# A change to a kernel

A Trainium2 kernel in raw Bass. Each change is traced through the code before it is run; then its result is given, and at the end why.

## The inputs

From the reference program:

~~~python
D_MODEL = 1024
BATCH = 1
SEQ = 256
DEPTH = 1
HEAD_DIM = 64
BLK = 128
A_GROUPS = ((128, 1), (512, 4), (2048, 16))
A_HEADS = 4
B_Q_HEADS = 8
B_KV_HEADS = 2
B_WINDOW = 128
C_HEADS = 4
N_BRANCH = 3
NUM_BUCKETS = 32
MAX_DISTANCE = max(w for w, _ in A_GROUPS)
D_FF = 4 * D_MODEL
CONV_WIDTH = 3
EPS = 1e-6
A_WIDTH = A_HEADS * HEAD_DIM
B_WIDTH = B_Q_HEADS * HEAD_DIM
C_WIDTH = C_HEADS * HEAD_DIM
B_GROUP = B_Q_HEADS // B_KV_HEADS
N_A_GROUP_HEADS = len(A_GROUPS) * A_HEADS
N_BIAS_HEADS = N_A_GROUP_HEADS + B_Q_HEADS
A_QKV_COLS = 3 * N_A_GROUP_HEADS * HEAD_DIM
B_Q_COLS = B_WIDTH
B_KV_COLS = 2 * B_KV_HEADS * HEAD_DIM
C_QKV_COLS = 3 * C_WIDTH
GATE_COLS = N_BRANCH * D_MODEL
OFF_B_Q = A_QKV_COLS
OFF_B_KV = OFF_B_Q + B_Q_COLS
OFF_C = OFF_B_KV + B_KV_COLS
OFF_GATE = OFF_C + C_QKV_COLS
IN_COLS = OFF_GATE + GATE_COLS
SCALE = HEAD_DIM ** -0.5
DEPTH_2 = 2
NA_HEADS = 8
GQA_Q_HEADS = 8
GQA_KV_HEADS = 2
GRID_W = 64
NA_WIN_ROWS = 8
NA_WIN_COLS = 16
def setup_inputs(seed=0):
    out = dict(first_inputs(seed))
    for name, value in second_inputs(seed + 1).items():
        if name != "x":
            out[name + "_2"] = value
    return out
def setup_inputs(seed=0):
    import zlib
    import numpy as np
    out = dict(_drawn_inputs(seed))
    spreads = {}
    factors = {'sinks': 4.972,
     'conv_b': 3.249,
     'norm_mix_2': 8.0,
     'gate_bias_2': 8.0,
     'qk_norm_2': 8.0,
     'na_rpb_2': 6.713,
     'swa_sink_2': 8.0,
     'norm_ffn_2': 8.0}
    for name, (base, spread) in spreads.items():
        noise = np.random.default_rng([zlib.crc32(name.encode()), seed]).standard_normal(out[name].shape)
        drawn = base * np.exp(spread * noise) if base else spread * noise
        out[name] = __import__('jax').numpy.asarray(drawn.astype(out[name].dtype))
    for name, factor in factors.items():
        out[name] = (out[name] * factor).astype(out[name].dtype)
    return out
~~~

## The kernel

This version passes the check below. Parts that the changes do not touch are left out, as marked.

~~~python
from contextlib import ExitStack, contextmanager
import numpy as np
import concourse.bass as bass
from concourse import mybir
F32 = mybir.dt.float32
F32R = mybir.dt.float32r
BF16 = mybir.dt.bfloat16
U32 = mybir.dt.uint32
ACT = mybir.ActivationFunctionType
ALU = mybir.AluOpType
AX = mybir.AxisListType
P = 128
D = 1024
S = 256
TT = S // P
KC = D // P
HD = 64
SCALE = HD ** -0.5
EPS = 1e-6
NEG = -1e30
LOWEST = -3.0e38
GC = 256
GW = KC * GC
HW = GW // 2
HC = KC // 2
SLOTS = 3
IN_QKV, IN_GATE, BR, WO = 15, 12, 4, 4
FF_BLOCKS = 32
TOK_1 = (6, 7, 8, 14)
G_GATE = IN_QKV
G_BR = IN_QKV + IN_GATE
G_WO = G_BR + BR
G_FF = G_WO + WO
G_LAYER = G_FF + FF_BLOCKS + FF_BLOCKS // 2
L_PROJ, L_GATE, L_PQ = 9, 8, 8
LG_GATE = L_PROJ
LG_BR = LG_GATE + L_GATE
LG_WO = LG_BR + BR
LG_PQ = LG_WO + WO
L_GROUPS = LG_PQ + L_PQ
LAYERS = 2
GROUPS = G_LAYER + LAYERS * L_GROUPS
HALVES, L_HALVES = 2 * GROUPS, 2 * L_GROUPS
F_HALF, L_HALF = 2 * G_FF, 2 * G_LAYER
F_BODY = 6
assert L_HALVES % SLOTS == 0 and F_BODY % SLOTS == 0
A_H, A_G, B_H, C_H = 4, 3, 8, 4
VAR = 4
EW = 384
NB_BUCKETS = 32
WO_ORDER = [(0, 0), (1, 0), (0, 1), (1, 1)] + [(g, h) for g in range(2, WO) for h in range(2)]
WO_HALVES = [2 * g + h for g, h in WO_ORDER]
NQ = 8
QK_HEADS = 3 * NQ + 2
QKW = QK_HEADS * HD
EARLY = 2
ROWS = 4
GRID_W = 64
# ... lines 59 to 63 left out
TOPK = 16
# ... lines 65 to 67 left out
RING = SETS * SET
# ... lines 69 to 72 left out
C_ID, C_TURN, C_BM, C_NB, C_NA, C_SW, C_COS, C_SIN, C_IOTA, C_END = np.cumsum(
# ... lines 74 to 99 left out
        before = self.base + self.n
# ... lines 101 to 107 left out
def build(nc, x_in, wstream, consts, onehot, relb, par1, par2, rpb, experts, out):
    ctx = ExitStack()
    with ctx:
        def sb(name, shape, dt=F32):
            return ctx.enter_context(nc.sbuf_tensor(name, shape, dt))
        def sem(name):
            return ctx.enter_context(nc.semaphore(name))
# ... lines 115 to 120 left out
        CONST = sb("consts", [P, C_END])
# ... lines 122 to 128 left out
        ps = ctx.enter_context(nc.psum_tensor("ps", [P, 8 * 512], F32))
        na_rows = nc.dram_tensor("na_rows", [LAYERS, P, NQ, NA_KK * GRID_W], F32).ap()
        scratch = nc.dram_tensor("bias_rows", [20, VAR * EW], F32).ap()
        def carve(region, at, *shape):
            n = int(np.prod(shape))
            v = region[:, at:at + n]
            if len(shape) > 1:
                names = "abcd"[:len(shape)]
                v = v.rearrange(f"p ({' '.join(names)}) -> p {' '.join(names)}",
                                **dict(zip(names, shape)))
            return v, at + n
        ident = CONST[:, C_ID:C_ID + P]
        turn = CONST[:, C_TURN:C_TURN + P]
        before = CONST[:, C_BM:C_BM + S]
# ... lines 143 to 170 left out
        erow, _ = carve(work, 0, VAR * EW)
        ohot, _ = carve(work, 2056, VAR * EW)
        relb_sb, _ = carve(work, 2056 + VAR * EW, 20)
# ... lines 174 to 176 left out
        va, b0 = carve(arena, b0, TT, NQ * HD)
# ... lines 178 to 180 left out
        qksq = [carve(work, at, TT, (h1 - h0) * HD)[0] for at, (h0, h1) in zip((2560, 8208), QK_PARTS)]
# ... lines 182 to 195 left out
        negm, sums, rsum = ([SMALL[:, at + 8 * turn:at + 8 * turn + 8] for turn in range(2)] for at in (224, 240, 256))
# ... lines 197 to 202 left out
        DIAG, _ = carve(arena, c0 + 5 * TOPK, RING, P)
        junk = HN
        def bank(b, n=1):
            return ps[:, b * 512:(b + n) * 512]
# ... lines 207 to 226 left out
        low_scores, llow_scores = sem("low_scores"), sem("layer_low_scores")
        scores_ready, logits_ready, probs_ready = sem("scores_ready"), sem("logits_ready"), sem("probs_ready")
        pT_ready, pT_taken = sem("pT_ready"), sem("pT_taken")
        lscores_ready, llogits_ready, lprobs_ready = sem("layer_scores_ready"), sem("layer_logits_ready"), sem("layer_probs_ready")
        lpT_ready, lpT_taken = sem("layer_pT_ready"), sem("layer_pT_taken")
# ... lines 232 to 265 left out
        def norm_act(act, nm, src, l, ready=None, between=None, rows=False, first=0, one=None):
            for t in range(TT):
                if t and between:
                    between()
                if ready is not None:
                    act.wait_ge(x_ready, ready + t + 1)
                ins = nc.scalar.activation(junk[:, t, first:], src(t)[:, first:], ACT.Square, accum_out=ssq[:, t:t + 1])
# ... lines 273 to 280 left out
        def norm_dve_rstd(dve, nm, l, split=None):
            if split is not None:
# ... lines 283 to 286 left out
            if split is not None:
# ... lines 288 to 293 left out
        def norm_dve_pre(dve, nm, l, gain_fm, gain_tok, first=None, at=0, split=None):
            norm_dve_rstd(dve, nm, l, split)
            if gain_tok is None:
# ... lines 297 to 301 left out
            if first is not None:
                split_lo(dve, first, at)
            for b in range(4):
                dve.wait_ge(nm.hi, 4 * l + b + 1)
                if gain_fm is None:
                    ins = nc.vector.tensor_tensor(two(FL, b), bank(b), two(FH, b), ALU.subtract)
                else:
                    for c in (2 * b, 2 * b + 1):
                        ins = nc.vector.scalar_tensor_tensor(out=FL[:, c, :], in0=ps[:, c * S:(c + 1) * S], scalar=gain_fm[:, c:c + 1],
                                                             in1=FH[:, c, :], op0=ALU.mult, op1=ALU.subtract)
                ins.then_inc(nm.hT, 1)
            if first is not None:
                for n in range(first + 1, first + SLOTS):
                    split_lo(dve, n, at)
        def norm_act_hi(act, nm, l, gain_fm, first=None, at=0):
            if first is not None:
                split_hi(act, first, at)
            for b in range(4):
                act.wait_ge(nm.xp, 4 * l + b + 1)
                if gain_fm is None:
                    ins = nc.scalar.activation(two(FH, b), bank(b), ACT.Copy)
                else:
                    for c in (2 * b, 2 * b + 1):
                        ins = nc.scalar.activation(FH[:, c, :], ps[:, c * S:(c + 1) * S], ACT.Copy, scale=gain_fm[:, c:c + 1])
                ins.then_inc(nm.hi, 1)
            if first is not None:
                for n in range(first + 1, first + SLOTS):
                    split_hi(act, n, at)
        def keep_warm(pe, turns, b=4):
            with pe.Fori(0, turns):
                for _ in range(4):
                    nc.tensor.matmul(bank(b), ZERO[:, 0:P], ZERO[:, :], start=True, stop=True)
        def norm_pe(pe, nm, l):
            pe.wait_ge(nm.hn, l * TT + TT)
            for b in range(4):
                for c in (2 * b, 2 * b + 1):
                    for t in range(TT):
                        ins = nc.tensor.transpose(ps[:, c * S + t * P:c * S + (t + 1) * P],
# ... lines 340 to 352 left out
        def ff_result(t):
            return ps[:, t * D:(t + 1) * D]
        def split_hi(act, n, at=0):
            per = 0 if isinstance(at, int) else at.landed
            base = 0 if isinstance(at, int) else at.halves
            act.wait_ge(w_landed[n % SLOTS], per + 16 * (n // SLOTS + 1))
            if n >= SLOTS:
                act.wait_ge(half_done, base + n - SLOTS + 1)
            nc.scalar.activation(WH[:, n % SLOTS, :], W[:, n % SLOTS, :], ACT.Copy).then_inc(w_hi, 1)
        def split_lo(dve, n, at=0):
            base = 0 if isinstance(at, int) else at.halves
            dve.wait_ge(w_hi, base + n + 1)
            nc.vector.tensor_tensor(WL[:, n % SLOTS, :], W[:, n % SLOTS, :], WH[:, n % SLOTS, :], ALU.subtract).then_inc(w_lo, 1)
        def split_pe(pe, n, at=0):
            base = 0 if isinstance(at, int) else at.halves
            pe.wait_ge(w_lo, base + n + 1)
            return WH[:, n % SLOTS, :], WL[:, n % SLOTS, :]
        class At:
            def __init__(self, i, halves):
                self.halves, self.landed = i * halves, i * (16 * halves // SLOTS)
        def product(out, stat, mov, start, stop):
            nc.tensor.matmul(out, stat[0], mov[0], start=start, stop=False)
            nc.tensor.matmul(out, stat[0], mov[1], start=False, stop=False)
            return nc.tensor.matmul(out, stat[1], mov[0], start=False, stop=stop)
        def cols(pair, at, n):
            return tuple(x[:, at:at + n] for x in pair)
        def feat(c, at, n):
            return FH[:, c, at:at + n], FL[:, c, at:at + n]
        def group_fm(pe, g, b, at=0, parts=(range(KC),), also=None, done=0):
            for h in range(2):
                w = split_pe(pe, 2 * g + h, at)
                for j, chunks in enumerate(parts):
                    if j == 0 and h < done:
                        continue
                    for c in chunks:
                        if also and h == 0:
                            also(c)
                        ins = product(ps[:, (b + j) * 512 + h * S:(b + j) * 512 + (h + 1) * S], cols(w, c * P, P), feat(c, 0, S),
                                      c == chunks[0], c == chunks[-1])
                ins.then_inc(half_done, 1)
        def half_tok(pe, n, b, h, at=0, also=None):
            if h == 0:
                nc.tensor.matmul(bank(b), ZERO[:, 0:P], ZERO[:, :], start=True, stop=False)
            w = split_pe(pe, n, at)
            for t in range(TT):
                for c in range(h * HC, (h + 1) * HC):
                    if also and t == 0:
                        also(c)
                    ins = product(ps[:, b * 512 + t * GC:b * 512 + (t + 1) * GC], feat(c, t * P, P), cols(w, c % HC * GC, GC),
                                  False, c == KC - 1 and t == TT - 1)
            ins.then_inc(half_done, 1)
        def group_tok(pe, g, b, at=0, also=None):
            for h in range(2):
                half_tok(pe, 2 * g + h, b, h, at, also)
        class Attn:
# ... lines 408 to 414 stand in the diff
                self.kind, self.bias, self.sink = kind, bias, sink
                self.n = len(rows)
                self.wide = width + (sink is not None)
                self.blocks = self.n * width // P
                self.copies = -(-self.blocks // 4)
                self.fills = self.copies + 1
                self.values = fill + self.copies
# ... lines 422 to 443 stand in the diff
                n = fill + f
                if n >= 2:
                    pe.wait_ge(A.pTt, l * A.fills + n - 1)
                for j, src in enumerate(sources[4 * f:4 * f + 4]):
                    ins = nc.tensor.transpose(ps[:, (4 + n % 2) * 512 + j * P:(4 + n % 2) * 512 + (j + 1) * P], src, ident)
                ins.then_inc(A.pTr, 1)
        def transposed_dve(dve, A, fill, count, dst, l, fills=None):
            for f in fills or range(-(-count // 4)):
                n, m = fill + f, min(4, count - 4 * f)
                dve.wait_ge(A.pTr, l * A.fills + n + 1)
                nc.vector.tensor_copy(dst[:, 4 * f * P:(4 * f + m) * P], ps[:, (4 + n % 2) * 512:(4 + n % 2) * 512 + m * P]).then_inc(A.pTt, 1)
        def probs_pe(pe, A, b, fills, l=0):
            per = b.width // P
            pe.wait_ge(A.probs, l * A.batches + b.at + 1)
            transposes_pe(pe, A, b.fill, [b.L[:, r, k * P:(k + 1) * P] for r in range(b.n) for k in range(per)], l, fills)
        def values_pe(pe, A, b, l=0):
            per = b.width // P
            pe.wait_ge(A.pTt, l * A.fills + b.fill + b.copies)
            out = bank(4 + b.values % 2)
            for r, (_, vals) in enumerate(b.rows):
                for k, v in enumerate(vals):
                    ins = nc.tensor.matmul(out[:, r * HD:(r + 1) * HD], PT[:, r * per + k, :], v,
                                           start=k == 0, stop=k == per - 1)
            ins.then_inc(A.pTr, 1)
        def logits_dve(dve, ch, A, b, l=0):
            if b.sink is not None:
                ch.step(nc.vector.tensor_copy(b.L[:, :, b.width:], b.sink.unsqueeze(2)))
            dve.wait_ge(A.scores, l * A.batches + b.at + 1)
            src, dst, bias = b.ps, b.L[:, :, 0:b.width], b.bias
            if len(bias.shape) == 3 and bias.shape[1] != b.n:
                src = ps[:, 0:b.n * b.width].rearrange("p (n w) -> p n w", n=bias.shape[1])
                dst = LG[b.turn][:, 0:b.n * b.width].rearrange("p (n w) -> p n w", n=bias.shape[1])
            ch.link(nc.vector.scalar_tensor_tensor(out=dst, in0=src, scalar=SCALE, in1=bias,
                                                   op0=ALU.mult, op1=ALU.add))
            nc.vector.tensor_reduce(negm[b.turn][:, 0:b.n], b.L, AX.X, ALU.max, negate=True).then_inc(A.logits, 1)
        def probs_act(act, A, b, half, l=0):
            if half == 0:
                act.wait_ge(A.logits, l * A.batches + b.at + 1)
            for r in range(half * b.n // 2, (half + 1) * b.n // 2):
                ins = nc.scalar.activation(b.L[:, r, :], b.L[:, r, :], ACT.Exp, bias=negm[b.turn][:, r:r + 1],
                                           accum_out=sums[b.turn][:, r:r + 1])
            if half:
                ins.then_inc(A.probs, 1)
        def probs_dve(dve, ch, A, b, fills, l=0):
            transposed_dve(dve, A, b.fill, b.blocks, PT.rearrange("p k n -> p (k n)"), l, fills)
            if b.kind == "softmax" and fills[0] == 0:
                ch.step(nc.vector.reciprocal(rsum[b.turn][:, 0:b.n], sums[b.turn][:, 0:b.n]))
        def heads_dve(dve, ch, A, b, l=0):
            n = b.values
            dve.wait_ge(A.pTr, l * A.fills + n + 1)
            dst, src = O[:, b.q, b.col:b.col + b.n * HD], bank(4 + n % 2)[:, 0:b.n * HD]
            if b.kind == "softmax":
                ch.sync()
                nc.vector.tensor_tensor(dst.rearrange("p (n d) -> p n d", n=b.n), src.rearrange("p (n d) -> p n d", n=b.n),
                                        view(rsum[b.turn], [1, b.n], [0, HD]), ALU.mult).then_inc(A.pTt, 1)
# ... lines 499 to 501 left out
        def stick_act(act, A, b):
            act.wait_ge(A.scores, b.at + 1)
            n = b.n * b.width
            nc.scalar.activation(beta[b.turn][:, 0:n], ps[:, 0:n], ACT.Sigmoid, scale=SCALE)
            nc.scalar.activation(keeps[:, b.turn, 0:n], ps[:, 0:n], ACT.Sigmoid, scale=-SCALE).then_inc(A.logits, 1)
        def stick_dve(dve, ch, A, b):
# ... lines 508 to 512 left out
            dve.wait_ge(A.logits, b.at + 1)
            k3 = keeps[:, b.turn, 0:n].rearrange("p (n w) -> p n w", n=b.n)
# ... lines 515 to 520 left out
            b3 = beta[b.turn][:, 0:n].rearrange("p (n w) -> p n w", n=b.n)
# ... lines 522 to 524 left out
        def heads_first(batches):
            batches[-2].values += EARLY
            batches[-1].fill += EARLY
            batches[-1].values += EARLY
        def heads_parts(eng, A, fill, l, fills):
            for f in fills:
                n = fill + f
                src = bank(6 + f if f < EARLY else 4 + n % 2)
                if eng is nc.scalar:
                    eng.wait_ge(A.pTr, l * A.fills + n + 1)
# ... lines 535 to 538 left out
        def turn_heads(pe, A, fill, l, fills):
            tiles = [O[:, t, c * P:(c + 1) * P] for c in range(KC) for t in range(TT)]
            if fills[0] >= EARLY:
                transposes_pe(pe, A, fill, tiles, l, fills)
                return
            for f in fills:
                for j, src in enumerate(tiles[4 * f:4 * f + 4]):
                    ins = nc.tensor.transpose(ps[:, (6 + f) * 512 + j * P:(6 + f) * 512 + (j + 1) * P], src, ident)
                ins.then_inc(A.pTr, 1)
        def early_heads_pe(pe, A, b, taken, l=0):
            pe.wait_ge(*taken)
            pe.wait_ge(A.pTt, l * A.fills + b.fill)
            turn_heads(pe, A, b.fill + b.copies, l, range(EARLY))
        def early_branch_pe(pe, A, b, g0, chunks, l=0, at=0):
            pe.wait_ge(A.pTt, l * A.fills + b.fill + b.copies + EARLY)
            for h in range(2):
                first_branch(pe, 2 * g0 + h, 0, h, chunks, at)
        def first_branch(pe, n, b, h, chunks, at):
            w = split_pe(pe, n, at)
            for c in chunks:
                product(ps[:, b * 512 + h * S:b * 512 + (h + 1) * S], cols(w, c * P, P), feat(c, 0, S), c == chunks[0], c == chunks[-1])
        def branches_pe(pe, A, fill, g0, parts, l=0, at=0):
            pe.wait_ge(A.pTt, l * A.fills + fill + EARLY)
            turn_heads(pe, A, fill, l, range(EARLY, 4))
            first_branch(pe, 2 * g0 + 2, 3, 0, parts[0], at)
            pe.wait_ge(A.pTt, l * A.fills + fill + 4)
            for g in range(BR):
                if g >= 2:
                    pe.wait_ge(br_taken, g - 1 if isinstance(l, int) else l * BR + BR + g - 1)
                group_fm(pe, g0 + g, 3 * (g % 2), at, parts=parts, done=(2, 1, 0, 0)[g])
        def merge_act(act, A, fill, g0, l=0, at=0):
            heads_parts(nc.scalar, A, fill, l, range(EARLY, 4))
            last = 2 * (g0 + BR) - 1
            for n in range(2 * g0, last):
                split_hi(act, n + SLOTS, at)
            act.wait_ge(half_done, (0 if isinstance(at, int) else at.halves) + last + 1)
            for g in range(BR):
                if g == BR - 1:
                    split_hi(act, last + SLOTS, at)
                act.wait_ge(merged, g + 1 if isinstance(l, int) else l * BR + BR + g + 1)
                nc.scalar.activation(two(FH, g), two(MT, g), ACT.Copy).then_inc(mt_hi, 1)
        def merge_dve(dve, ch, A, fill, g0, n_br, gates, l=0, at=0):
            heads_parts(nc.vector, A, fill, l, range(EARLY, 4))
            dve.wait_ge(*gates)
            done = 0 if isinstance(l, int) else l * BR + BR
            def merge(g):
                base = 0 if isinstance(at, int) else at.halves
                dve.wait_ge(half_done, base + 2 * (g0 + g) + 2)
                b = 3 * (g % 2)
                dst = two(MT, g)
                tmp = PT.rearrange("p k n -> p (k n)")[:, (g % 2) * 1024:(g % 2) * 1024 + (n_br - 1) * 512]
                for j in range(n_br):
                    ins = nc.vector.tensor_tensor(dst if j == 0 else tmp[:, (j - 1) * 512:j * 512], bank(b + j),
                                                  two(GT[:, KC * j:KC * (j + 1), :], g), ALU.mult)
                    if j < n_br - 1:
                        ch.step(ins)
                ins.then_inc(br_taken, 1)
                dve.wait_ge(br_taken, done + g + 1)
                ch.sync()
                for j in range(1, n_br):
                    ins = nc.vector.tensor_tensor(dst, dst, tmp[:, (j - 1) * 512:j * 512], ALU.add)
                    if j < n_br - 1:
                        ch.link(ins)
                ins.then_inc(merged, 1)
            def lower(g):
                dve.wait_ge(mt_hi, done + g + 1)
                nc.vector.tensor_tensor(two(FL, g), two(MT, g), two(FH, g), ALU.subtract).then_inc(mt_lo, 1)
            for g in range(BR):
                split_lo(dve, 2 * (g0 + g) + SLOTS, at)
                if g < BR - 1:
                    split_lo(dve, 2 * (g0 + g) + 1 + SLOTS, at)
                else:
                    for e in range(BR - 1):
                        lower(e)
                merge(g)
            split_lo(dve, 2 * (g0 + BR) - 1 + SLOTS, at)
            lower(BR - 1)
        def wo_pe(pe, gates, g0, l=0, at=0):
            done = 0 if isinstance(l, int) else l * BR + BR
            for n, (g, h) in enumerate(WO_ORDER):
                if g < 2:
                    pe.wait_ge(*gates)
                elif h == 0:
                    pe.wait_ge(wo_taken, g - 1 if isinstance(l, int) else l * (WO - 1) + WO + g - 1)
                half_tok(pe, 2 * g0 + n, 6 + g % 2, h, at,
# ... lines 624 to 630 stand in the diff
        def add1(**kw):
            batches1.append(Batch(len(batches1), sum(b.fills for b in batches1), **kw))
        def half(tile3, c, h, sl):
            return tile3[HD * h:HD * (h + 1), c, sl]
        def rows_a(heads, q):
            rows = []
            for h in heads:
                hs = [(g * A_H + h) for g in range(A_G)]
                rows.append(([(half(aqT, j // 2, j % 2, slice(q * P, (q + 1) * P)),
                               half(akT, j // 2, j % 2, slice(0, (q + 1) * P))) for j in hs],
                             [av[:, k, j * HD:(j + 1) * HD] for j in hs for k in range(q + 1)]))
            return rows
        a_blocks = biasA.rearrange("p h g w -> p (h g) w")
        add1(rows=rows_a(range(4), 0), width=3 * P, q=0, col=0, kind="softmax", bias=a_blocks[:, :, P:S])
        for h in (0, 2):
            add1(rows=rows_a((h, h + 1), 1), width=3 * S, q=1, col=h * HD, kind="softmax",
                 bias=a_blocks[:, 3 * h:3 * h + 6, :])
        for q in range(TT):
            rows = [([(half(bqT, h % 4, h // 4, slice(q * P, (q + 1) * P)),
                       bkT[HD * (h // 4):HD * (h // 4 + 1), 0:(q + 1) * P])],
                     [bv[:, k, HD * (h // 4):HD * (h // 4 + 1)] for k in range(q + 1)]) for h in range(B_H)]
            add1(rows=rows, width=(q + 1) * P, q=q, col=A_H * HD, kind="softmax",
                 bias=biasB[:, :, (1 - q) * P:S], sink=PAR[:, P_SK:P_SK + B_H])
        for q in range(TT):
            rows = [([(half(cqT, h // 2, h % 2, slice(q * P, (q + 1) * P)),
                       half(ckT, h // 2, h % 2, slice(0, (q + 1) * P)))],
                     [cv[:, k, h * HD:(h + 1) * HD] for k in range(q + 1)]) for h in range(C_H)]
# ... lines 658 to 663 stand in the diff
            order = []
            for b in batches[1:]:
                order += [("S", b)] + ([("V", batches[b.at - 2])] if b.at > 1 else []) + turned(batches[b.at - 1])
            return order
        def last_steps(batches):
            b, last = batches[-2:]
            return [("O", b), ("V", b), ("T", last, range(last.copies)), ("P", b), ("V", last)]
        order1 = ["G"] * 9 + ["B", "G", ("S", batches1[0]), "G", "G"] + attention(batches1)
        order1 += ["G"] * (IN_QKV + IN_GATE - order1.count("G")) + last_steps(batches1)
        assert order1.count("G") == IN_QKV + IN_GATE
        QK_FILLS = (4, 3)
        qk_fill = (0, QK_FILLS[0])
        batches2 = []
        for kind in range(2):
            for q in range(TT):
                rows = []
                for h in range(NQ):
                    if kind == 0:
                        c, k, part = h // 2, 4 + h // 2, h % 2
                        vals = [va[:, t, h * HD:(h + 1) * HD] for t in range(TT)]
                    else:
                        c, k, part = 8 + h % 4, 12, h // 4
                        vals = [vb[:, t, HD * part:HD * (part + 1)] for t in range(TT)]
                    rows.append(([(half(qkT, c, part, slice(q * P, (q + 1) * P)), half(qkT, k, part, slice(0, S)))], vals))
                if kind == 0:
                    bias, sink = naB[:, :, (2 - 2 * q) * GRID_W:(2 - 2 * q) * GRID_W + S], None
                else:
                    bias = view(CONST[:, C_SW + q * S:C_SW + q * S + S], [0, NQ], [1, S])
                    sink = PAR[:, Q_SK:Q_SK + NQ]
                batches2.append(Batch(len(batches2), sum(QK_FILLS) + sum(b.fills for b in batches2), rows=rows, width=S, q=q,
                                      col=kind * NQ * HD, kind="softmax", bias=bias, sink=sink))
# ... lines 695 to 701 stand in the diff
        assert order2.count("G") == L_PROJ + L_GATE
        N2 = L_PROJ + L_GATE + L_PQ
        block = ctx.enter_context(nc.Block())
        @block.sync
        def _(sp):
            sp.dma_start(X[:, :, :], x_in.rearrange("(t p) d -> p t d", p=P)).then_inc(x_loaded, 16)
            sp.dma_start(CONST[:, :], consts).then_inc(const_loaded, 16)
            for n in range(SLOTS):
                sp.dma_start(W[:, n, :], wstream[n]).then_inc(w_landed[n], 16)
            whole = (HALVES - SLOTS) // SLOTS
            with sp.Fori(0, whole) as k:
                for s in range(SLOTS):
                    sp.wait_ge(w_lo, k * SLOTS + s + 1)
                    sp.dma_start(W[:, s, :], wstream[k * SLOTS + SLOTS + s]).then_inc(w_landed[s], 16)
            for n in range(SLOTS + whole * SLOTS, HALVES):
                sp.wait_ge(w_lo, n - SLOTS + 1)
                sp.dma_start(W[:, n % SLOTS, :], wstream[n]).then_inc(w_landed[n % SLOTS], 16)
            sp.wait_ge(x_ready, 2 * TT + 3 * LAYERS)
            sp.dma_start(out.rearrange("(t p) d -> p t d", p=P), X[:, :, :]).then_inc(out_stored, 16)
            sp.wait_ge(out_stored, 16)
        @block.gpsimd
        def _(pool):
            nc.gpsimd.memset(ZERO[:, :], 0.0)
            nc.gpsimd.memset(lbase, 0.0).then_inc(zeroed, 1)
            for l in range(LAYERS):
                for r in range(2):
                    for h in range(NQ):
                        pool.wait_ge(half_done, F_HALF + 2 + 2 * ((l * 2 + r) * NQ + h))
                        at = ((l * NQ + h) * RPB_R + 5 - r) * GRID_W * RPB_PAD + GRID_W - 1
                        pool.dma_start(na_rows[l, r * GRID_W:(r + 1) * GRID_W, h, :].rearrange("p (k n) -> p k n", k=NA_KK),
                                       bass.AP(tensor=rpb.tensor, offset=at, ap=[[RPB_PAD - 1, GRID_W], [GRID_W * RPB_PAD, NA_KK], [1, GRID_W]])).then_inc(na_stored, 16)
            pool.wait_ge(const_loaded, 16)
            with pool.Fori(0, LAYERS) as l:
                wait_alone(pool, qk_normed, l + 1, pool_passed)
                q4 = QK[:, :, 2 * NQ * HD:].rearrange("p t (h s d) -> p t h s d", s=2, d=32)
                x1, x2 = q4[:, :, :, 0, :], q4[:, :, :, 1, :]
                cos = view(CONST[:, C_COS:C_COS + 1], [32, TT], [0, 10], [1, 32])
                sin = view(CONST[:, C_SIN:C_SIN + 1], [32, TT], [0, 10], [1, 32])
                r4 = [rots[j // 2][:, j % 2, :].rearrange("p (t h d) -> p t h d", t=TT, h=10) for j in range(4)]
                for j, (a, c) in enumerate(((x1, cos), (x2, sin), (x1, sin), (x2, cos))):
                    nc.gpsimd.tensor_tensor(r4[j], a, c, ALU.mult).then_inc(turned_parts, 1)
                wait_alone(pool, turned_parts, l * 4 + 4, pool_passed)
                nc.gpsimd.tensor_tensor(x1, r4[0], r4[1], ALU.subtract).then_inc(qk_ready, 1)
                nc.gpsimd.tensor_tensor(x2, r4[2], r4[3], ALU.add).then_inc(qk_ready, 1)
                with pool.Fori(0, STEPS // 2) as i:
                    for b in range(2):
                        wait_alone(pool, routed, l * ROUTES + i * 2 + b + 1, pool_passed)
                        for c in range(PASSES):
                            use = l * USES + i * (2 * PASSES) + b * PASSES + c
                            for q in range(SETS):
                                if (b, c, q) == (0, 0, 1):
                                    for n in range(L_HALF + L_HALVES - SLOTS, L_HALF + L_HALVES):
                                        wait_alone(pool, w_landed[n % SLOTS], At(l, L_HALVES).landed + 16 * (n // SLOTS + 1), pool_passed)
# ... lines 755 to 760 left out
        def _(pe):
# ... lines 762 to 774 left out
            for what in order1:
                if what == "G":
# ... lines 777 to 779 left out
                    if g == 11:
                        b = (6 + g % 2) * 512
                        for h in range(2):
                            w = split_pe(pe, 2 * g + h)
                            for t in range(h * TT + 1 - h):
                                for c in range(KC):
                                    out = ps[:, b:b + S] if h == 0 else ps[:, b + S + t * P:b + S + (t + 1) * P]
                                    k = feat(c, 0, S) if h == 0 else feat(c, t * P, P)
                                    stat, mov = (cols(w, c * P, P), k) if h == 0 else (k, cols(w, c * P, P))
                                    ins = product(out, stat, mov, c == 0, c == KC - 1)
# ... lines 790 to 795 left out
                elif what == "B":
                    pe.wait_ge(bias_loaded, 64)
                    for n in range(BIAS_FILLS):
                        if n >= 4:
                            pe.wait_ge(bias_taken, n - 3)
                        nc.tensor.matmul(bank(n % 4), turn, hank[:, n * 512:(n + 1) * 512], start=True, stop=True).then_inc(bias_turned, 1)
                    pe.wait_ge(bias_taken, BIAS_FILLS)
                elif what[0] == "S":
                    b = what[1]
                    pe.wait_ge(proj_taken, 9 if b.at < 3 else 12 if b.at < 5 else 15)
                    scores_pe(pe, AT1, b)
                elif what[0] == "T":
                    probs_pe(pe, AT1, what[1], what[2])
                elif what[0] == "O":
                    early_heads_pe(pe, AT1, what[1], (proj_taken, IN_QKV + IN_GATE))
                elif what[0] == "P":
                    early_branch_pe(pe, AT1, what[1], G_BR, PARTS1[0])
                else:
                    values_pe(pe, AT1, what[1])
            branches_pe(pe, AT1, fill_o1, G_BR, PARTS1)
# ... lines 816 to 818 left out
            def down(n, at, gated, last):
                for j in range(2):
                    pe.wait_ge(ff_gated, gated + j + 1)
                    w = split_pe(pe, n + j, at)
                    for t in range(TT):
                        for h in range(2):
                            ins = product(bank(2 * t + h), cols((FGH[:, j, :], FGL[:, j, :]), t * P, P), cols(w, h * 512, 512),
                                          False, last and j == 1)
# ... lines 827 to 839 left out
            with pe.Fori(0, LAYERS) as l:
# ... lines 841 to 844 left out
                for what in order2:
# ... lines 846 to 851 left out
                    elif what[0] == "Q":
                        part = what[1]
                        h0, h1 = QK_PARTS[part]
                        pe.wait_ge(qk_ready, l * 3 + 2 * part + 1)
                        transposes_pe(pe, AT2, qk_fill[part], [QK[:, t, c * P:(c + 1) * P] for c in range(h0 // 2, h1 // 2) for t in range(TT)],
                                      l, what[2])
                    elif what[0] == "S":
                        part = what[1].at // TT
                        pe.wait_ge(lpT_taken, l * L_FILLS + qk_fill[part] + QK_FILLS[part])
                        scores_pe(pe, AT2, what[1], l)
                    elif what[0] == "T":
                        pe.wait_ge(lproj_taken, l * N2 + L_PROJ)
                        probs_pe(pe, AT2, what[1], what[2], l)
                    elif what[0] == "O":
                        early_heads_pe(pe, AT2, what[1], (lproj_taken, l * N2 + L_PROJ + L_GATE), l)
                    elif what[0] == "P":
                        early_branch_pe(pe, AT2, what[1], G_LAYER + LG_BR, PARTS2[0], l, at)
                    else:
                        values_pe(pe, AT2, what[1], l)
                branches_pe(pe, AT2, fill_o2, G_LAYER + LG_BR, PARTS2, l, at)
# ... lines 872 to 874 left out
                def key_scores(h):
# ... lines 876 to 878 left out
                    for t in range(TT):
                        for s in range(2):
                            ins = nc.tensor.matmul(ps[:, (4 + h % 2) * 512 + (t * 2 + s) * NKEY:(4 + h % 2) * 512 + (t * 2 + s + 1) * NKEY],
# ... lines 882 to 908 left out
        def _(act):
# ... lines 910 to 922 left out
            norm_act_hi(act, n_attn, 0, PAR[:, P_G1:P_G1 + KC], first=0)
# ... lines 924 to 957 left out
            for what in order1:
                if what == "G":
                    split_hi(act, 2 * g + SLOTS)
                    if due:
                        probs_act(act, AT1, *due.pop(0))
# ... lines 963 to 967 left out
                elif what[0] == "S":
                    for b, half in due:
                        probs_act(act, AT1, b, half)
                    due = []
                    stick_act(act, AT1, what[1])
                elif what[0] == "O":
                    heads_parts(nc.scalar, AT1, what[1].fill + what[1].copies, 0, range(EARLY))
            gates_act(3 * KC, (proj_taken, IN_QKV + IN_GATE))
            merge_act(act, AT1, fill_o1, G_BR)
# ... lines 977 to 981 left out
            norm_act(act, n_post, unnormed, 0, first=EARLY_D)
            norm_act(act, n_ffn, stream, 0, ready=0, rows=True)
            norm_act_hi(act, n_ffn, 0, PAR[:, P_G2:P_G2 + KC])
            def ff_init_act(j, cvw, done):
                act.wait_ge(half_done, done)
# ... lines 987 to 1003 left out
            with act.Fori(0, FF_BLOCKS // 2 - 1) as i:
                at = At(i, F_BODY)
                split_hi(act, F_HALF + 6, at)
                for j in range(2):
# ... lines 1008 to 1011 left out
                    ff_init_act(j, taps, at.halves + F_HALF + 6 + 2 * j)
# ... lines 1013 to 1019 left out
            with act.Fori(0, LAYERS) as l:
# ... lines 1021 to 1028 left out
                norm_act_hi(act, n_mix, l, PAR[:, Q_G:Q_G + KC], first=L_HALF, at=at)
                def take2(g):
                    act.wait_ge(half_done, at.halves + L_HALF + 2 * g + 2)
# ... lines 1032 to 1044 left out
                    for part, last in enumerate((3, 6)):
                        h0, h1 = QK_PARTS[part]
                        if g == last:
                            act.wait_ge(lproj_taken, l * N2 + last + 1)
                            nc.scalar.activation(qksq[part], QK[:, :, h0 * HD:h1 * HD], ACT.Square).then_inc(qksq_ready, 1)
                        elif g == last + 1:
                            act.wait_ge(qkvar_ready, l * 2 + part + 1)
                            nc.scalar.activation(hrstd[part], hssq[part], ACT.Sqrt).then_inc(qkstd_ready, 1)
                g, due = 0, []
                for what in order2:
                    if what == "G":
                        split_hi(act, L_HALF + 2 * g + SLOTS, at)
                        if due:
                            probs_act(act, AT2, *due.pop(0), l)
# ... lines 1059 to 1063 left out
                    elif what[0] == "O":
                        heads_parts(nc.scalar, AT2, what[1].fill + what[1].copies, l, range(EARLY))
                gates_act(2 * KC, (lproj_taken, l * N2 + L_PROJ + L_GATE))
                merge_act(act, AT2, fill_o2, G_LAYER + LG_BR, l, at)
# ... lines 1068 to 1072 left out
                norm_act(act, n_peer, stream, l, first=EARLY_D)
# ... lines 1074 to 1081 left out
                for j in range(L_PQ):
# ... lines 1083 to 1085 left out
                    act.wait_ge(half_done, at.halves + L_HALF + 2 * (LG_PQ + j) + 2)
# ... lines 1087 to 1115 left out
        def _(dve):
            ch = Chain(dve, dve_step)
            dve.wait_ge(x_loaded, 16)
            norm_dve_pre(dve, n_attn, 0, PAR[:, P_G1:P_G1 + KC], None, first=0)
# ... lines 1120 to 1128 left out
            for what in order1:
# ... lines 1130 to 1133 left out
                if what == "G":
# ... lines 1135 to 1137 left out
                    if stick:
                        stick_dve(dve, ch, AT1, stick)
# ... lines 1140 to 1142 left out
                elif what[0] == "T":
                    probs_dve(dve, ch, AT1, what[1], what[2])
                elif what[0] == "V":
                    heads_dve(dve, ch, AT1, what[1])
                elif what[0] == "O":
                    heads_parts(nc.vector, AT1, what[1].fill + what[1].copies, 0, range(EARLY))
                elif what[0] == "P":
                    pass
                elif what[1].kind == "softmax":
                    logits_dve(dve, ch, AT1, what[1])
                else:
                    stick = what[1]
            merge_dve(dve, ch, AT1, fill_o1, G_BR, 3, (gates_on, 1))
# ... lines 1156 to 1197 left out
            with ch.loop(FF_BLOCKS // 2 - 1, 4) as i:
# ... lines 1199 to 1208 left out
                for j in range(2):
                    dve.wait_ge(half_done, at.halves + F_HALF + 9 + j)
# ... lines 1211 to 1219 left out
            with dve.Fori(0, LAYERS) as l:
                dve.wait_ge(x_ready, l * 3 + 2 * TT)
                at = At(l, L_HALVES)
                norm_dve_pre(dve, n_mix, l, PAR[:, Q_G:Q_G + KC], None, first=L_HALF, at=at)
# ... lines 1224 to 1230 left out
                def heads_var(part):
                    dve.wait_ge(qksq_ready, l * 2 + part + 1)
                    ch.link(nc.vector.tensor_reduce(hssq[part], qksq[part].rearrange("p t (h d) -> p (t h) d", d=HD), AX.X, ALU.add))
                    nc.vector.tensor_scalar(hssq[part], hssq[part], 1.0 / HD, EPS, ALU.mult, ALU.add).then_inc(qkvar_ready, 1)
                def heads_normed(part):
                    h0, h1 = QK_PARTS[part]
                    n = h1 - h0
                    dve.wait_ge(qkstd_ready, l * 2 + part + 1)
                    ch.link(nc.vector.reciprocal(hrstd[part], hrstd[part]))
                    qk = QK[:, :, h0 * HD:h1 * HD]
                    qk4 = qk.rearrange("p t (h d) -> p t h d", d=HD)
                    ch.link(nc.vector.tensor_tensor(qk4, qk4, view(hrstd[part], [n, TT], [1, n], [0, HD]), ALU.mult))
                    return nc.vector.tensor_tensor(qk, qk, view(PAR[:, Q_QKN + h0 * HD:Q_QKN + h1 * HD], [0, TT], [1, n * HD]), ALU.mult)
                g, later = 0, []
                for what in order2:
# ... lines 1246 to 1261 left out
                    elif what[0] == "S":
                        logits_dve(dve, ch, AT2, what[1], l)
                    elif what[0] == "Q":
                        h0, h1 = QK_PARTS[what[1]]
                        transposed_dve(dve, AT2, qk_fill[what[1]], h1 - h0, qkT[:, h0 // 2:h1 // 2, :].rearrange("p c n -> p (c n)"), l, what[2])
                    elif what[0] == "T":
                        probs_dve(dve, ch, AT2, what[1], what[2], l)
                    elif what[0] == "O":
                        heads_parts(nc.vector, AT2, what[1].fill + what[1].copies, l, range(EARLY))
                    elif what[0] == "V":
                        heads_dve(dve, ch, AT2, what[1], l)
                merge_dve(dve, ch, AT2, fill_o2, G_LAYER + LG_BR, 2, (gates_on, l + 2), l, at)
                for g in range(WO):
                    los(LG_WO + g)
                    dve.wait_ge(half_done, at.halves + L_HALF + 2 * LG_WO + wo_done(g))
# ... lines 1277 to 1281 left out
                def route(k, b):
                    rc = Chain(dve, route_step)
                    def top16(vals, best, where):
                        rc.link(nc.vector.max(best[:, 0:8], vals))
                        rc.link(nc.vector.max_index(where[:, 0:8], best[:, 0:8], vals))
                        rc.link(nc.vector.match_replace(vals, best[:, 0:8], vals, LOWEST))
                        rc.link(nc.vector.max(best[:, 8:16], vals))
                        rc.step(nc.vector.max_index(where[:, 8:16], best[:, 8:16], vals))
# ... lines 1290 to 1301 left out
                    def indices():
# ... lines 1303 to 1306 left out
                        both = tuple((j, eq, eq.rearrange("p (k a) -> p k a", a=TOPK)) for j, eq in enumerate((eqA, eqB)))
# ... lines 1308 to 1329 left out
                for part, halves in zip(route(0, 0), (1, 2, 2, 3, L_HALVES)):
                    part()
                    for n in range(nxt, min(nxt + halves, L_HALVES)):
                        split_lo(dve, L_HALF + n, at)
                    nxt += halves
# ... lines 1335 to 1364 left out
                for t in range(TT):
                    dve.wait_ge(acc_ready, l * TT + t + 1)
                    nc.vector.tensor_tensor(X[:, t, :], X[:, t, :], ps[:, 2 * t * 512:(2 * t + 2) * 512], ALU.add).then_inc(x_ready, 1)
# ... lines 1368 to 1376 left out
def shape_constants():
# ... lines 1378 to 1399 left out
    for v, (step, limit) in enumerate(((1, 128), (4, 512), (16, 2048), (1, 127))):
# ... lines 1401 to 1405 left out
def pack(w, tok=()):
    n = w.shape[1] // GC
# ... lines 1408 to 1415 left out
def lay_out(i):
# ... lines 1417 to 1419 left out
    bq = w[:, 2304:2816].reshape(D, 8, HD)[:, pairs].reshape(D, 512)
# ... lines 1421 to 1429 left out
    for l in range(LAYERS):
        w = i["w_in_2"][l]
        qb = w[:, 1536:2048].reshape(D, 8, HD)[:, pairs].reshape(D, 512)
# ... lines 1433 to 1436 left out
        qkn = cat([np.broadcast_to(n[j], (c, HD)).reshape(-1) for j, c in ((0, 8), (1, 8), (2, 8), (3, 2))])
        par2.append(cat([by_feature(i["norm_mix_2"][l]), by_feature(i["gate_bias_2"][l].reshape(-1)), rows_on_all(i["swa_sink_2"][l]),
# ... lines 1439 to 1441 left out
        rpb.append(np.broadcast_to(padded[:, :, None, :], (NQ, RPB_R, GRID_W, RPB_PAD)))
# ... lines 1443 to 1454 left out
def kernel(**inputs):
    import concourse.bacc as bacc
    from concourse.bass_utils import run_bass_kernel_spmd as run
# ... lines 1458 to 1460 left out
    for name, a in laid.items():
        arrays["in_" + name] = np.ascontiguousarray(a, dtype=np.float32)
        args.append(nc.dram_tensor("in_" + name, a.shape, F32, kind="ExternalInput").ap())
# ... lines 1464 to 1466 left out
~~~

## The check

Each version is built for the chip and then run in the instruction-level simulator with its race detector on. The run must end, and the outputs must be finite and agree with the reference within bounds. A version can fail by a data race, a semaphore race, a deadlock, NaN or inf, wrong values, a read of memory that it has not written, or a refusal by the build. The simulator fills memory that was never written with NaN and refuses most reads of bytes that still belong to an earlier tile. The race detector takes semaphore waits and drains, with what follows from them, as order. Queue order serves between TensorE's matmuls and transposes, except in the row-tile case below; on another engine it does not order a compute instruction's write after an earlier compute instruction's read, whatever the distance. It also counts as data races, when nothing orders them, two engines on one PSUM bank and 32-partition quadrant, reads included; two matmuls from different row tiles of one tiling mode into one bank and quadrant; and two Pool instructions in which different Q7 cores both read or both write the same 16 partitions, the cores being counted from each operand's start partition. A wait on an engine's compute instruction covers its earlier compute instructions. Most reads of SBUF or PSUM bytes last written under another tensor's name are refused, padding included.

## Change 1, to the kernel above

~~~diff
--- before.py
+++ after.py
@@ -408,7 +408,11 @@
             def __init__(self, low, scores, logits, probs, pTr, pTt, batches, fills):
                 self.low, self.scores, self.logits, self.probs = low, scores, logits, probs
                 self.pTr, self.pTt = pTr, pTt
-                self.batches, self.fills = batches, fills
+                self.batches, self.fills = len(batches), fills
+                self.lows = 0
+                for b in batches:
+                    self.lows += in_turns(places_of(b)) is None
+                    b.low = self.lows
         class Batch:
             def __init__(self, at, fill, rows, width, q, col, kind, bias=None, sink=None):
                 self.at, self.fill, self.rows, self.width, self.q, self.col = at, fill, rows, width, q, col
@@ -422,22 +426,35 @@
                 self.turn = at % 2
                 self.L = LG[self.turn][:, 0:self.n * self.wide].rearrange("p (n w) -> p n w", n=self.n)
                 self.ps = ps[:, 0:self.n * width].rearrange("p (n w) -> p n w", n=self.n)
-        def scores_pe(pe, A, b, l=0):
-            if b.at:
-                pe.wait_ge(A.logits, l * A.batches + b.at)
+        def in_turns(places):
+            def go_on(done, rest):
+                if not rest:
+                    return done
+                for n, (p, at, _, _) in enumerate(rest):
+                    if not done or p != done[-1][0] and at // 512 != done[-1][1] // 512:
+                        found = go_on(done + [rest[n]], rest[:n] + rest[n + 1:])
+                        if found:
+                            return found
+                return None
+            return go_on([], places)
+        def places_of(b):
             places = []
             for r, (pieces, _) in enumerate(b.rows):
                 at = r * b.width
                 for q, k in pieces:
                     places.append((q.base_partition(), at, q, k))
                     at += k.shape[-1]
-            for part in (0, HD):
-                for p, at, q, k in places:
-                    if p == part:
-                        ins = nc.tensor.matmul(ps[:, at:at + k.shape[-1]], q, k, start=True, stop=True)
-                if part == 0:
+            return places
+        def scores_pe(pe, A, b, l=0):
+            if b.at:
+                pe.wait_ge(A.logits, l * A.batches + b.at)
+            places, last = places_of(b), 0
+            order = in_turns(places)
+            for p, at, q, k in order or sorted(places, key=lambda place: place[0]):
+                if not order and p and not last:
                     ins.then_inc(A.low, 1)
-                    pe.wait_ge(A.low, l * A.batches + b.at + 1)
+                    pe.wait_ge(A.low, l * A.lows + b.low)
+                ins, last = nc.tensor.matmul(ps[:, at:at + k.shape[-1]], q, k, start=True, stop=True), p
             ins.then_inc(A.scores, 1)
         def transposes_pe(pe, A, fill, sources, l, fills=None):
             for f in fills or range(-(-len(sources) // 4)):
@@ -624,7 +641,6 @@
                          also=(lambda c: c % 2 or pe.wait_ge(mt_lo, done + c // 2 + 1)) if g == 0 else None)
         def wo_done(g):
             return WO_ORDER.index((g, 1)) + 1
-        AT1 = Attn(low_scores, scores_ready, logits_ready, probs_ready, pT_ready, pT_taken, 7, 0)
         PARTS1 = range(0, 2), range(2, 6), range(6, 8)
         PARTS2 = range(0, 4), range(4, 8)
         batches1 = []
@@ -658,6 +674,7 @@
             add1(rows=rows, width=(q + 1) * P, q=q, col=(A_H + B_H) * HD, kind="stick")
         fill_o1 = sum(b.fills for b in batches1)
         heads_first(batches1)
+        AT1 = Attn(low_scores, scores_ready, logits_ready, probs_ready, pT_ready, pT_taken, batches1, 0)
         def turned(b):
             return ["G", ("T", b, range(0, min(2, b.copies)))] + (["G", ("T", b, range(2, b.copies))] if b.copies > 2 else ["G"])
         def attention(batches):
@@ -695,7 +712,7 @@
         fill_o2 = sum(QK_FILLS) + sum(b.fills for b in batches2)
         heads_first(batches2)
         L_FILLS = fill_o2 + 4
-        AT2 = Attn(llow_scores, lscores_ready, llogits_ready, lprobs_ready, lpT_ready, lpT_taken, 4, L_FILLS)
+        AT2 = Attn(llow_scores, lscores_ready, llogits_ready, lprobs_ready, lpT_ready, lpT_taken, batches2, L_FILLS)
         order2 = ["G"] * (L_PROJ - 2) + [("Q", 0, range(0, 2)), "G", ("Q", 0, range(2, 4)), "G",
                                          ("S", batches2[0]), "G", "G", ("Q", 1, range(0, 2)), ("Q", 1, range(2, 3))]
         order2 += attention(batches2) + last_steps(batches2)
~~~

### Trace

1. Hunks in order.
 - `Attn.__init__` now takes a list of batches, keeps `len(batches)`, and numbers `b.low` by counting batches for which `in_turns(places_of(b))` is None.
 - `in_turns` (a search for an order) and `places_of` are new. `scores_pe` either issues the found order with no wait, or sorts by partition and keeps the `A.low` increment and wait. This touches PSUM banks 0 to 3 and the semaphores `low_scores` and `layer_low_scores`.
 - `AT1` is constructed later, after `heads_first(batches1)`, with `batches1` in place of 7.
 - `AT2` gets `batches2` in place of 4.

2. Do the counts hold? `batches1` gets 1 + 2 (A), 2 (B) and 2 (C) entries, which is 7. `batches2` gets 2 kinds times 2 values of q, which is 4. So `l * A.batches + b.at` keeps its values. `self.low` on Attn stays the semaphore, while `b.low` is an attribute on Batch, so the names do not clash. The printed uses of `AT1` (the calls in the engine blocks) all come after its new place. Closed.

3. Does the fallback path keep its arithmetic? With order None, `sorted(...)` puts p = 0 first. At the first p = 64, `not order and p and not last` is true: the previous `ins` increments `A.low` and the wait is for `l * A.lows + b.low`. Then `last` is 64 and the test stays false. One increment is made per fallback batch, and `b.low` counts those inclusively, in issue order. For layer l the base is l times the fallback batches per layer. Values and increments agree, so there is no deadlock here.

4. Which batches fall back? The rule is `p != done[-1][0] and at // 512 != done[-1][1] // 512`: each neighbour must differ in both row tile and bank.
 - C, q = 0: width 128, four heads at 0, 128, 256, 384, all in bank 0. None; the wait stays.
 - C, q = 1: width 256, heads h0 (p0, bank 0), h1 (p64, bank 0), h2 (p0, bank 1), h3 (p64, bank 1). After h0 comes h3, then only h2 has p0 and it shares bank 1. From the other starts it is the same. None; the wait stays.

5. B batches: part is `h // 4`.
 - q = 0, width 128: heads 0-3 are p0 at 0 to 511, bank 0; heads 4-7 are p64 in bank 1. The search alternates 0, 4, 1, 5, and so on. Each bank is written from one row tile only.
 - q = 1, width 256: heads 0-3 lie in banks 0 and 1, heads 4-7 in banks 2 and 3. Again one row tile per bank. For these, dropping the wait leaves no pair of row tiles in one bank.
 - The second kind in `batches2` has the same `h // 4` split at width 256, and is equally clean.

6. A, q = 0: width 3 * P = 384, four heads, three pieces of 128. In `rows_a`, j = 4g + h, so `j % 2` equals h % 2. Places:
 - h0, p0: 0, 128, 256, all bank 0.
 - h1, p64: 384 (bank 0), 512 and 640 (bank 1).
 - h2, p0: 768, 896 (bank 1), 1024 (bank 2).
 - h3, p64: 1152, 1280, 1408 (bank 2).
 An order exists: 0, 512, 128, 640, 1024, 384, 768, 1152, 896, 1280, 256, 1408. Every neighbour pair changes row tile and bank. So `in_turns` returns some order of this kind, and no wait is emitted for batch 0. Whichever order it returns, bank 0 holds p0 writes (0, 128, 256) and a p64 write (384).

7. A, q = 1, batches 1 and 2: width 768, two heads, pieces of 256. p0: 0, 256 (bank 0), 512 (bank 1). p64: 768 (bank 1), 1024, 1280 (bank 2). The search run by hand gives 0, then 768 (p64, bank 1), 256 (bank 0), 1024 (bank 2), 512 (p0, bank 1), 1280 (bank 2). Bank 1 is written from row tile 64 at position two and from row tile 0 at position five, with no wait between.

8. First kind of `batches2`: width 256, part `h % 2`, bank `h // 2`. Every one of banks 0 to 3 has one p0 and one p64 write. The search starts h0 (bank 0), h3 (bank 1), h4 (bank 2). A full order exists: h0, h3, h4, h1, h6, h5, h2, h7 has banks 0, 1, 2, 0, 3, 2, 1, 3. So this batch also issues without a wait, and h0 and h1 meet in bank 0.

9. Is the distance between such writes an order? The operands have K = 64 at start partitions 0 and 64, so they are two row tiles of one tiling mode. The outputs span all 128 partitions, so the quadrants coincide. The Trainium skill's PSUM page says different row tiles cannot access one bank at once and that software must synchronise them. The check takes queue order between TensorE instructions except across row tiles. Between position 1 (p0, bank 0) and position 6 (p64, bank 0) of step 6, the p0 chain and the p64 chain are each ordered in themselves, but no semaphore wait links them. Matmuls of the other row tile in between link nothing either.

10. Could something else link them? The tensor engine skill page says MATMULs start and complete in program order, but the PSUM page still reports collisions between row tiles, and the check names row tiles as the exception. In the earlier code the link was `pe.wait_ge(A.low, l * A.batches + b.at + 1)`. In the ordered path that line is not reached, because `not order` is false. The only wait in the path is on `A.logits`, before the batch.

11. Remaining places. The final `ins.then_inc(A.scores, 1)` sits on the last issued matmul, and a wait on it covers earlier TensorE instructions, so the readers are ordered. The matmuls each use `start=True` on disjoint columns and are complete in one instruction, so clearing bits in the bank costs no sum; values are unaffected by the new order. The search covers at most 12 places, so the build's backtracking is small.

12. Weighing. Counts, the fallback semaphore and the values hold. The fault met first is in batch 0: row tiles 0 and 64 both write bank 0, all quadrants, with only neighbours kept apart and no wait between. This does not depend on the schedule if order is judged by semaphores. The doubt is whether the detector accepts the intervening matmuls as separation in time. The forecast is a data race on a PSUM bank.

Verdict before the run: it fails with a data race (chance of passing: 30 in 100).

### Result

The version failed with a data race.

~~~text
PsumBankConflict: PSUM bank conflict (core 0): PE WRITE(ps) and the earlier PE WRITE(ps) both use PSUM bank 0, partitions 0-31, and nothing orders them: the earlier instruction is PE instruction #532 and engine PE is only synchronized with PE instructions through #481. PSUM collision: two Tensor Engine matmuls from different row tiles (stationary operands at SBUF partitions 0 and 64, tiling mode 64x128) write the same PSUM bank quadrant (partitions 0-127 and 0-127) without ordering. The PE array runs different row tiles of one tiling mode concurrently; on trn2 this is NRT error 1004 (PSUM_COLLISION) at 4 or more fp32 columns per matmul and silently wrong sums at 1-2 columns.
Prior Instruction I-944 :  PE Matmult out=[dt.float32@ps_set+128:[[4096, 128], [1, 128]]] in=[dt.float32@arena_set+2048:[[12800, 64], [1, 128]], dt.float32@arena_set+512:[[12800, 64], [1, 128]]] start_tensor_calc=True stop_tensor_calc=True tile_size=(64, 128) tile_position=(0, 0) 
Current Instruction I-947 :  PE Matmult out=[dt.float32@ps_set+384:[[4096, 128], [1, 128]]] in=[dt.float32@arena_set+820736:[[12800, 64], [1, 128]], dt.float32@arena_set+819200:[[12800, 64], [1, 128]]] start_tensor_calc=True stop_tensor_calc=True tile_size=(64, 128) tile_position=(64, 0) 
~~~

## Trying a fix

Step 9 names this fault on step 6's placement: the writes to `ps` columns 128 and 384 are row tiles 0 and 64, both in bank 0. The message orders the second only after PE #481, not #532. `in_turns` must refuse any batch whose row tiles share a bank.

~~~diff
--- before.py
+++ after.py
@@ -437,5 +437,7 @@
                             return found
                 return None
-            return go_on([], places)
+            banks = {at // 512 for _, at, _, _ in places}
+            owners = {(at // 512, p) for p, at, _, _ in places}
+            return go_on([], places) if len(owners) == len(banks) else None
         def places_of(b):
             places = []
~~~

Batches 0, 1, 2, 5 and 6 of `batches1` and the first two of `batches2` regain the `A.low` wait; `A.lows` becomes 5 and 2, matching the increments. The four `h // 4` batches keep alternating without a wait, since each bank has one row tile. The remaining risk is that the old wait also ordered something unseen in those four. The preceding `A.logits` wait should cover their bank reuse, so a pass is likely. Chance of passing: 92 in 100.

The patched version passed the check.

The run confirms that refusing a shared bank removes the race; the patched version was not run on a chip. The patch cures the fault and keeps the wait-free order for the four `h // 4` batches. It gives up alternation in batches 0 to 2 of `batches1` and the first two of `batches2`. "regain the `A.low` wait" is false for batches 5 and 6, which never lost it: step 4 has them falling back.

## Why change 1 failed

The rule that decides comes from the check's message and from the Trainium skill's PSUM page: matmuls from different row tiles of one tiling mode need synchronisation by software wherever they write one bank and quadrant, however many matmuls stand between them.

Before the change, every matmul at partition 0 was issued first and a wait on `A.low` preceded the rest.

The PSUM page makes the hazard real on trn2. Whether writes with two matmuls between them actually overlap there is not settled.

The trace in hindsight. Step 6 found the batch and bank, and step 9 decided it by denying that distance or intervening matmuls order two row tiles. The message names columns 128 and 384 where step 9 names positions 1 and 6, a pair with the same lack of order. Steps 4, 7 and 8 recount correctly.

The result settles step 12's doubt: the detector does not accept intervening matmuls as separation. Steps 7 and 8 describe further unordered pairs, not reported because the run stopped earlier; in the patched version those batches fall back to the wait as well.

To carry over. When a reordering of matmuls replaces a wait between row tiles, check every pair that shares a PSUM bank and quadrant, not just adjacent ones. Alternating row tiles and banks between neighbours leaves later pairs without an order.
